# A change to a kernel

A Trainium2 kernel in Tile. Each change is traced through the code before it is run; then its result is given, and at the end why.

## The inputs

From the reference program:

~~~python
D_MODEL = 1024
BATCH = 1
SEQ = 512
DEPTH = 1
SSD_EXPAND = 2
D_INNER = SSD_EXPAND * D_MODEL
SSD_HEAD_DIM = 64
SSD_HEADS = D_INNER // SSD_HEAD_DIM
SSD_GROUPS = 8
D_STATE = 128
SSD_CONV = 4
SSD_CHUNK = 128
SSD_CONV_DIM = D_INNER + 2 * SSD_GROUPS * D_STATE
SSD_NORM_GROUP = D_INNER // SSD_GROUPS
ATTN_WINDOWS = (128, 512, 2048)
ATTN_DILATIONS = (1, 4, 16)
ATTN_N_GROUPS = 3
ATTN_HEADS_PER_GROUP = 8
ATTN_HEAD_DIM = 64
ATTN_BLOCK = 128
ATTN_WIDTH = ATTN_N_GROUPS * ATTN_HEADS_PER_GROUP * ATTN_HEAD_DIM
ATTN_OUT = ATTN_HEADS_PER_GROUP * ATTN_HEAD_DIM
D_FF = 2816
FFN_CONV = 3
EPS = 1e-6
IN_WIDTHS = (D_INNER, SSD_CONV_DIM, SSD_HEADS, ATTN_WIDTH, ATTN_WIDTH, ATTN_WIDTH, D_MODEL, D_MODEL)
IN_SPLITS = tuple(sum(IN_WIDTHS[:i + 1]) for i in range(len(IN_WIDTHS) - 1))
D_IN_PROJ = sum(IN_WIDTHS)
kernel_name = 'hybrid_ssd_dilated_attn_block'
_drawn_inputs = setup_inputs
def setup_inputs(seed: int = 0) -> dict:
    key = jax.random.key(seed)
    ks = jax.random.split(key, 20)
    f32 = jnp.float32
    def dense(k, shape, fan_in):
        return jax.random.normal(k, shape, f32) * fan_in ** -0.5
    def gain(k, shape):
        return 1.0 + 0.05 * jax.random.normal(k, shape, f32)
    x = jax.random.normal(ks[0], (BATCH, SEQ, D_MODEL), f32)
    norm1_g = gain(ks[1], (DEPTH, D_MODEL))
    w_in = dense(ks[2], (DEPTH, D_MODEL, D_IN_PROJ), D_MODEL)
    ssd_conv_w = dense(ks[3], (DEPTH, SSD_CONV, SSD_CONV_DIM), SSD_CONV)
    ssd_conv_b = 0.02 * jax.random.normal(ks[4], (DEPTH, SSD_CONV_DIM), f32)
    dt0 = jnp.exp(jax.random.uniform(ks[5], (DEPTH, SSD_HEADS), f32, math.log(1e-3), math.log(1e-1)))
    dt_bias = dt0 + jnp.log(-jnp.expm1(-dt0))
    a_log = jnp.log(jax.random.uniform(ks[6], (DEPTH, SSD_HEADS), f32, 1.0, 16.0))
    d_skip = 1.0 + 0.1 * jax.random.normal(ks[7], (DEPTH, SSD_HEADS), f32)
    ssd_norm_g = gain(ks[8], (DEPTH, D_INNER))
    w_ssd_proj = dense(ks[9], (DEPTH, D_INNER, D_MODEL), D_INNER)
    q_norm_g = gain(ks[10], (DEPTH, ATTN_HEAD_DIM))
    k_norm_g = gain(ks[11], (DEPTH, ATTN_HEAD_DIM))
    w_attn_proj = dense(ks[12], (DEPTH, ATTN_OUT, D_MODEL), ATTN_OUT)
    w_out = dense(ks[13], (DEPTH, D_MODEL, D_MODEL), D_MODEL)
    norm2_g = gain(ks[14], (DEPTH, D_MODEL))
    w_up = dense(ks[15], (DEPTH, D_MODEL, 2 * D_FF), D_MODEL)
    ffn_conv_w = dense(ks[16], (DEPTH, FFN_CONV, 2 * D_FF), FFN_CONV)
    ffn_conv_b = 0.02 * jax.random.normal(ks[17], (DEPTH, 2 * D_FF), f32)
    w_down = dense(ks[18], (DEPTH, D_FF, D_MODEL), D_FF)
    return {'x': x, 'norm1_g': norm1_g, 'w_in': w_in, 'ssd_conv_w': ssd_conv_w, 'ssd_conv_b': ssd_conv_b,
            'dt_bias': dt_bias, 'a_log': a_log, 'd_skip': d_skip, 'ssd_norm_g': ssd_norm_g,
            'w_ssd_proj': w_ssd_proj, 'q_norm_g': q_norm_g, 'k_norm_g': k_norm_g,
            'w_attn_proj': w_attn_proj, 'w_out': w_out, 'norm2_g': norm2_g, 'w_up': w_up,
            'ffn_conv_w': ffn_conv_w, 'ffn_conv_b': ffn_conv_b, 'w_down': w_down}
def setup_inputs(seed=0):
    import zlib
    import numpy as np
    out = dict(_drawn_inputs(seed))
    spreads = {}
    factors = {'ssd_conv_b': 3.782, 'q_norm_g': 8.0, 'k_norm_g': 8.0, 'ffn_conv_b': 4.343}
    for name, (base, spread) in spreads.items():
        noise = np.random.default_rng([zlib.crc32(name.encode()), seed]).standard_normal(out[name].shape)
        drawn = base * np.exp(spread * noise) if base else spread * noise
        out[name] = __import__('jax').numpy.asarray(drawn.astype(out[name].dtype))
    for name, factor in factors.items():
        out[name] = (out[name] * factor).astype(out[name].dtype)
    return out
~~~

## The kernel

This version passes the check below. Parts that the changes do not touch are left out, as marked.

~~~python
from contextlib import ExitStack
import concourse.bass as bass
import concourse.tile as tile
from concourse import mybir
from concourse.masks import make_identity
from concourse._compat import with_exitstack
F32 = mybir.dt.float32
F32R = mybir.dt.float32r
AF = mybir.ActivationFunctionType
ALU = mybir.AluOpType
AX = mybir.AxisListType
PSUM = bass.MemoryType.PSUM
DRAM = bass.MemoryType.DRAM
P = 128
S = 512
NT = S // P
D = 1024
KD = D // P
EPS = 1e-6
NEG = -1.0e30
# ... lines 21 to 28 stand in the diff
NF = DFF // P
@with_exitstack
def kernel_body(
    ctx: ExitStack,
    tc: tile.TileContext,
    x, norm1_g, w_in, ssd_conv_w, ssd_conv_b, dt_bias, a_log, d_skip, ssd_norm_g,
    w_ssd_proj, q_norm_g, k_norm_g, w_attn_proj, w_out, norm2_g, w_up,
    ffn_conv_w, ffn_conv_b, w_down, out,
):
    nc = tc.nc
    x, out = x[0], out[0]
    w_in, w_ssd_proj, w_attn_proj, w_out, w_up, w_down = (
        w[0] for w in (w_in, w_ssd_proj, w_attn_proj, w_out, w_up, w_down))
    def stt(o, a, s, b, op0, op1):
        nc.vector.scalar_tensor_tensor(o, a, s, b, op0=op0, op1=op1)
    def pool(name, side="left", bufs=1):
        return tc.tile_pool(name=name, bufs=bufs, side=side, reuse_waits="tile")
    cp = ctx.enter_context(pool("const"))
    wp = ctx.enter_context(pool("weights"))
    pp = ctx.enter_context(tc.tile_pool(name="psum", bufs=1, space=PSUM))
    dp = ctx.enter_context(tc.tile_pool(name="dram", bufs=1, space=DRAM))
    def bank(tag, name):
        return pp.tile([P, 512], F32, tag=tag, name=name, bufs={"mm": 4, "tr": 2, "aux": 2}[tag])
    def chan_piece(w, c0, n, k0=0, nk=KD):
        return w[k0 * P:(k0 + nk) * P, c0:c0 + n].rearrange("(k p) c -> p k c", p=P)
    pieces = []
    def v_pieces(g):
        return [chan_piece(w_in, V0 + g * 512, 512, k, 2) for k in range(0, KD, 2)]
    pieces += v_pieces(0)
    pieces += [chan_piece(w_in, c0 + g * 512 + j * P, P) for g in range(3) for c0 in (Q0, K0) for j in range(4)]
    pieces += v_pieces(1) + v_pieces(2)
    for g in range(8):
        pieces += [chan_piece(w_in, c, P) for c in (
            B0 + g * P, C0 + g * P, XS0 + g * 256, XS0 + g * 256 + P, Z0 + g * 256, Z0 + g * 256 + P)]
    pieces += [chan_piece(w_in, c0 + m * P, P) for c0 in (GS0, GA0) for m in range(KD)]
    pieces += [chan_piece(w_attn_proj, m * 256, 256, 0, 4) for m in range(4)]
    pieces += [chan_piece(w_ssd_proj, m * 512, 512, k, 2) for m in range(2) for k in range(0, 16, 2)]
    pieces += [chan_piece(w_out, n * 512, 512, k, 2) for n in range(2) for k in range(0, KD, 2)]
    first_up = len(pieces)
    pieces += [chan_piece(w_up, i * DFF + m * P, P) for m in range(NF) for i in range(2)]
    pieces += [chan_piece(w_down, n * 512, 512, k, 2) for k, n in
               ((0, 1), (2, 1), (4, 1), (0, 0), (2, 0), (14, 0), (4, 0), (16, 0), (18, 0), (20, 0))]
    raws, made = [], []
    used = [0]
    marks = {}
    def load_piece():
        n = len(raws)
        raw = wp.tile([P, pieces[n].shape[1], pieces[n].shape[2]], F32, tag="raw", name=f"raw{n}", bufs=3)
        nc.sync.dma_start(raw, pieces[n])
        raws.append(raw)
    def make_piece():
        n = len(made)
        if n == len(pieces):
            return
        if n == len(raws):
            load_piece()
        raw, shape = raws[n], list(raws[n].shape)
        hi = wp.tile(shape, F32R, tag="whi", name=f"whi{n}", bufs=3)
        lo = wp.tile(shape, F32R, tag="wlo", name=f"wlo{n}", bufs=3)
        nc.scalar.copy(hi, raw)
        marks["lo"] = nc.vector.tensor_sub(lo, raw, hi.bitcast(F32))
        made.append((hi, lo))
    def prefetch(n=2):
        while len(made) < min(used[0] + n, len(pieces)):
            make_piece()
    def next_piece(ahead=1):
        i = used[0]
        used[0] += 1
        while len(made) < min(i + 1 + ahead, len(pieces)):
            make_piece()
        return made[i]
    sides = []
    def tick():
        for s in list(sides):
# ... lines 103 to 105 left out
            try:
                s[1] = (next(s[0]) or 1) - 1
            except StopIteration:
                sides.remove(s)
    def start(gen, wait=0):
        sides.append([gen, wait])
    def finish():
        while sides:
            tick()
    def mm_chan(ps, w, xh, xl, c=0, n=P, nk=KD, t0=0, nt=S, ticks=True, lo_first=False):
# ... lines 116 to 125 left out
    ctx.enter_context(tc.manual_schedule(engines={mybir.EngineType.PE}))
    ident = cp.tile([P, P], F32, tag="ident", name="ident")
    make_identity(nc, ident)
# ... lines 129 to 136 left out
    triu = cp.tile([P, P], F32, tag="triu", name="triu")
    nc.gpsimd.affine_select(out=triu, in_=ones, pattern=[[1, P]], compare_op=ALU.is_ge,
# ... lines 139 to 153 left out
    acs = cp.tile([P, NT, 32], F32, tag="acs", name="acs")
    dtt = cp.tile([P, NT, 32], F32, tag="dtt", name="dtt")
    dtd = cp.tile([P, NT, 32], F32, tag="dtd", name="dtd")
    cdec = cp.tile([P, NT, 32], F32, tag="cdec", name="cdec")
# ... lines 158 to 167 left out
    comb = comb_cm.__enter__()
    hT_cm = pool("hT")
    hT = hT_cm.__enter__()
# ... lines 171 to 175 left out
    yp = yp_cm.__enter__()
    ysb = yp.tile([P, 16, S], F32, tag="ysb", name="ysb")
    def wide(b):
        return ysb[:, b:b + 2, :].rearrange("p a b -> p (a b)")
    def rstd(ss, rs, n):
        nc.vector.tensor_scalar(ss, ss, 1.0 / n, EPS, op0=ALU.mult, op1=ALU.add)
        return nc.gpsimd.tensor_tensor(rs, ss, nhalf.broadcast_to(tuple(ss.shape)) if ss.shape[1] > 1 else nhalf, op=ALU.pow)
    def transpose_half(hn, t, half, name, oh, ol):
        ps = bank("tr", f"tr_{name}{t}_{half}")
        for k in range(4):
            kk = half * 4 + k
            nc.tensor.transpose(ps[:, k * P:(k + 1) * P], hn[:, kk * P:(kk + 1) * P], ident)
        p3 = ps.rearrange("p (k t) -> p k t", k=4)
        o = (slice(None), slice(half * 4, half * 4 + 4), slice(t * P, (t + 1) * P))
        nc.scalar.copy(oh[o], p3)
        return lambda: nc.vector.tensor_sub(ol[o], p3, oh[o].bitcast(F32))
    gbr = ysb[0:1, 14:16, :].rearrange("p a b -> p (a b)")
    nc.sync.dma_start(gbr, norm1_g)
    for t in range(NT):
# ... lines 195 to 197 left out
    def warm(n, name):
        ps = bank("tr", f"ps_warm{name}")
# ... lines 200 to 202 left out
    def gain(i):
        ps = bank("aux", f"ps_gb{i}")
        nc.tensor.matmul(ps, ones[0:1, :], gbr[:, i * 512:(i + 1) * 512], start=True, stop=True)
        gb1.append(ps)
# ... lines 207 to 216 left out
    def first_scale(t, half):
        c = slice(half * 512, (half + 1) * 512)
# ... lines 219 to 224 left out
    def params():
        r1, r2, r3, r4 = (ysb[:n, 12, i * P:(i + 1) * P] for i, n in enumerate((128, 111, 88, 44)))
        dskr = ysb[:, 13, 0:32]
# ... lines 228 to 239 left out
        yield 4
        ps = bank("tr", "ps_sc")
        o = 0
        for r, n in ((r1, 128), (r2, 111), (r3, 88), (r4, 44)):
            nc.tensor.transpose(ps[:, o:o + n], r, ident[:n, :n])
            o += n
        nc.vector.tensor_copy(sc[:, :371], ps[:, :371])
        with tc.issue_after(marks["pow"].ins):
# ... lines 248 to 250 left out
            for i in range(2):
                c = slice(i * 64, (i + 1) * 64)
                nc.gpsimd.tensor_copy(dsk[c, :], dskr[c].rearrange("p (b i) -> p i b", i=2)[:, i, :])
    def time_steps():
        def small(i):
            return ysb[:, 13, i * P:(i + 1) * P] if i < 4 else ysb[:, 15, (i - 4) * P:(i - 3) * P]
        wdt = ysb[:, 14, 0:256].rearrange("p (k c) -> p k c", k=KD)
# ... lines 258 to 260 left out
        yield 8
# ... lines 262 to 266 left out
        yield 1
        ps = bank("aux", "ps_dt")
# ... lines 269 to 272 left out
        dtr = ysb[0:64, 12, :]
        nc.scalar.activation(dtr, ps[:64, :], AF.Identity, bias=dtb, scale=1.0)
        yield 2
        ps = bank("aux", "ps_dtT")
        for c in range(NT):
            nc.tensor.transpose(ps[:, c * 64:(c + 1) * 64], dtr[:, c * P:(c + 1) * P], ident[:64, :64])
        v, e, r, s_, s2, h = (small(i) for i in range(6))
        dt4 = ps[:, :256].rearrange("p (c i h) -> p i c h", c=NT, i=2)
        v3 = v.rearrange("p (c h) -> p c h", c=NT)
# ... lines 282 to 285 left out
        yield 1
# ... lines 287 to 291 left out
        yield 1
# ... lines 293 to 295 left out
        yield 1
        nc.vector.tensor_scalar(v, v, 0.0, None, op0=ALU.max)
        dt2 = dtt.rearrange("p c h -> p (c h)")
        stt(dt2, h, 2.0, v, ALU.mult, ALU.add)
        av = small(6)
        stt(av.rearrange("p (c h) -> p c h", c=NT), dtt, -1.0, abc.unsqueeze(1).broadcast_to((P, NT, 32)),
            ALU.mult, ALU.mult)
        yield 5
        ps = bank("aux", "ps_acs")
        nc.tensor.matmul(ps[:, 0:P], triu, av, start=True, stop=True)
# ... lines 306 to 313 left out
        nc.vector.tensor_mul(dtd.rearrange("p c h -> p (c h)"), dt2, dd)
        nc.scalar.activation(ea, acs2, AF.Exp)
        yield 2
        ps = bank("aux", "ps_acsT")
        nc.tensor.transpose(ps[:, 0:P], acs2, ident)
        nc.tensor.transpose(ps[:, P:2 * P], ea, ident)
        at = ysb[:, 14, 256:512].rearrange("p (j l) -> p j l", j=2)
        nc.vector.tensor_copy(at, ps[:, :2 * P].rearrange("p (j l) -> p j l", j=2))
        for j, scr in enumerate((scr_a, scr_e)):
            for c in range(NT):
                nc.sync.dma_start(scr[:, c * P:(c + 1) * P], at[c * 32:(c + 1) * 32, j, :])
# ... lines 325 to 327 left out
    aa = aa_cm.__enter__()
    ab_cm = pool("attn_b", side="right")
    ab = ab_cm.__enter__()
    mneg = aa.tile([P, 5, P], F32, tag="mneg", name="mneg")
    def masks():
        for j in range(4):
            nc.vector.tensor_scalar(mneg[:, j, :], (triu, tril)[j % 2], -NEG, NEG, op0=ALU.mult, op1=ALU.add)
        res4 = aa.tile([P, 4], F32, tag="res4", name="res4")
        nc.vector.reduce_sum(res4, ident.rearrange("p (a b) -> p b a", b=4), axis=AX.X)
        nc.vector.tensor_mul(mneg[:, 4, :].rearrange("p (a b) -> p a b", b=4),
                             tril.rearrange("p (a b) -> p a b", b=4),
                             res4.unsqueeze(1).broadcast_to((P, 32, 4)))
        nc.vector.tensor_scalar(mneg[:, 4, :], mneg[:, 4, :], -NEG, NEG, op0=ALU.mult, op1=ALU.add)
        yield 1
    start(masks(), 3)
    kts = [(aa, ab)[i].tile([P, 4, S], F32, tag=f"kt{i}", name=f"kt{i}") for i in range(2)]
    vts = [(aa, ab)[i].tile([P, NT, 512], F32, tag=f"vt{i}", name=f"vt{i}") for i in range(2)]
    qts = [(aa, ab)[i].tile([P, 4, S], F32, tag=f"qt{i}", name=f"qt{i}") for i in range(2)] + [ysb[:, 0:4, :]]
    sts = [comb.tile([P, NT, 2, 8], F32, tag=f"st{g}", name=f"st{g}") for g in range(3)]
# ... lines 347 to 350 left out
    def proj_tok(g, name, fin, first=False):
        pss = [bank("mm", f"ps_{name}{b}") for b in range(NT)]
# ... lines 353 to 358 left out
        if first:
            used[0] = 2
            with tc.manual_schedule(engines={mybir.EngineType.DVE, mybir.EngineType.Activation}):
# ... lines 362 to 408 left out
        for kq in range(3 if first else 0, 4):
            w = next_piece()
            for b in range(NT):
# ... lines 412 to 418 left out
    def proj_chan(g, which):
        nm = f"{which}_{g}"
        dest = kts[g % 2] if which else qts[g]
        sq = []
        for j in range(4):
            w = next_piece()
            ps = bank("mm", f"ps_qk{nm}_{j}")
            mm_chan(ps, w, hh, hl)
            o = dest[:, j, :]
            if g == 0:
                nc.scalar.copy(o, ps)
            else:
                nc.scalar.copy(o.rearrange("p (q i) -> p q i", q=4), ps.rearrange("p (i q) -> p q i", q=4))
            tick()
            sq.append(ab.tile([P, S], F32, tag="qsq", name=f"qsq{nm}_{j}", bufs=4))
            nc.scalar.activation(sq[j], o, AF.Square)
        start(norm_heads(which, g, dest, sq), 1)
    def norm_heads(which, g, dest, sq):
        nm = f"{which}_{g}"
        scr = scr_q[2 * g + which]
        ps = bank("aux", f"ps_hs{nm}")
        for j in range(4):
            nc.tensor.matmul(ps[j * 32:(j + 1) * 32, :], heads, sq[j], start=True, stop=True)
        hs = ab.tile([P, S], F32, tag="hs", name=f"hs{nm}", bufs=1)
        nc.scalar.activation(hs, ps, AF.Identity, bias=epsb, scale=1.0 / 64)
        for j in range(4):
            nc.gpsimd.dma_start(scr[0, 2 * j:2 * j + 2, :], hs[j * 32:j * 32 + 2, :])
        rv = ab.tile([P, 32], F32, tag="hrv", name=f"hrv{nm}", bufs=1)
        nc.gpsimd.dma_start(rv, scr[0].rearrange("h (p c) -> (h p) c", c=32))
        nc.gpsimd.tensor_tensor(rv, rv, nhalf.broadcast_to((P, 32)), op=ALU.pow)
# ... lines 449 to 453 left out
        yield 12
        for i in range(2):
# ... lines 456 to 458 left out
            if i == 0:
                yield 1
    pv = {}
    def chain(g, j, b, nb):
        nm = f"{g}_{j}_{b}"
        qt, kt, vt, st = qts[g], kts[g % 2], vts[g % 2], sts[g]
        blocks, w = [], 0
        for q in range(b, b + nb):
            nk = 2 if (g == 0 and q > 0) else 1
            blocks.append((q, nk, w))
            w += nk * P
        pss = [bank(tag, f"ps_s{nm}_{h}") for h, tag in enumerate(("mm", "mm") if g == 0 else ("aux", "tr"))]
        for q, nk, o in blocks:
            for h in range(2):
                hp = slice(h * 64, (h + 1) * 64)
# ... lines 474 to 476 left out
        for h in range(2):
            s = aa.tile([P, 512], F32, tag="s", name=f"s{nm}_{h}", bufs=6)
            ss.append(s)
# ... lines 480 to 482 left out
            else:
                nc.vector.tensor_add(s.rearrange("p (r k) -> p r k", k=P), pss[h].rearrange("p (r k) -> p r k", k=P),
                                     mneg[:, (1, 4)[g - 1]].unsqueeze(1).broadcast_to((P, nb, P)))
            if blocks[0][1] == blocks[-1][1]:
                nc.vector.reduce_max(st[:, b:b + nb, 0, 2 * j + h],
                                     s.rearrange("p (r k) -> p r k", r=nb), axis=AX.X, negate=True)
            else:
                for q, nk, o in blocks:
                    nc.vector.reduce_max(st[:, q, 0, 2 * j + h:2 * j + h + 1], s[:, o:o + nk * P], axis=AX.X, negate=True)
            for q, nk, o in blocks:
                nc.scalar.activation(s[:, o:o + nk * P], s[:, o:o + nk * P], AF.Exp,
                                     bias=st[:, q, 0, 2 * j + h:2 * j + h + 1],
                                     accum_out=st[:, q, 1, 2 * j + h:2 * j + h + 1])
        pts = []
        for h in range(2):
            if g == 0:
                if h == 0:
                    yield 4
            else:
                yield LAG if h == 0 else 1
            pst = bank("tr", f"ps_pt{nm}_{h}")
            for o in range(0, w, P):
                nc.tensor.transpose(pst[:, o:o + P], ss[h][:, o:o + P], ident)
            pt = aa.tile([P, 512], F32, tag="pt", name=f"pt{nm}_{h}", bufs=4)
            nc.scalar.copy(pt[:, :w], pst[:, :w])
            pts.append(pt)
        yield PVLAG
        if b == 0:
            pv[g, j] = bank("aux", f"ps_pv{g}_{j}")
        pso = pv[g, j]
        for q, nk, o in blocks:
            for h in range(2):
                for kb in range(nk):
                    nc.tensor.matmul(pso[h * 64:(h + 1) * 64, q * P:(q + 1) * P],
                                     vt[:, q - nk + 1 + kb, (2 * j + h) * 64:(2 * j + h + 1) * 64],
                                     pts[h][:, o + kb * P:o + (kb + 1) * P], start=(kb == 0), stop=(kb == nk - 1))
        if b + nb == NT:
            o = ysb[:, 4 + 4 * g + j, :]
            if g == 0:
                nc.vector.tensor_copy(o, pso)
            else:
                nc.vector.tensor_copy(o.rearrange("p (i q) -> p q i", q=4), pso.rearrange("p (q i) -> p q i", q=4))
            if j == 3:
                for c in range(NT):
                    dst = (stat[c * P:(c + 1) * P, g, :] if g == 0 else
                           stat.rearrange("(i q) g s -> q i g s", q=4)[c, :, g, :])
                    nc.sync.dma_start(dst, st[:, c].rearrange("p a h -> p (a h)"))
                if g == 2:
                    start(combine(), COMB)
    def launch(g):
        nb = 2 if g == 0 else 4
        for j in range(4):
            for b in range(0, NT, nb):
                start(chain(g, j, b, nb))
                yield 2
    def combine():
        st = comb.tile([P, NT, 3, 2, 8], F32, tag="cst", name="cst")
        nc.sync.dma_start(st, stat.rearrange("(t p) g (a h) -> p t g a h", p=P, a=2))
        yield 1
        mx = comb.tile([P, NT, 8], F32, tag="mx", name="mx")
        nc.vector.tensor_tensor(mx, st[:, :, 0, 0, :], st[:, :, 1, 0, :], op=ALU.min)
        nc.vector.tensor_tensor(mx, mx, st[:, :, 2, 0, :], op=ALU.min)
        f = comb.tile([P, NT, 3, 8], F32, tag="f", name="f")
        for g in range(3):
            nc.vector.tensor_sub(f[:, :, g, :], mx, st[:, :, g, 0, :])
        nc.scalar.activation(f, f, AF.Exp)
        den = comb.tile([P, NT, 8], F32, tag="den", name="den")
        tmp = comb.tile([P, NT, 3, 8], F32, tag="tmp", name="tmp")
        for g in range(3):
            nc.vector.tensor_mul(tmp[:, :, g, :], f[:, :, g, :], st[:, :, g, 1, :])
        nc.vector.tensor_add(den, tmp[:, :, 0, :], tmp[:, :, 1, :])
        nc.vector.tensor_add(den, den, tmp[:, :, 2, :])
        nc.vector.reciprocal(den, den)
        for g in range(3):
            nc.vector.tensor_mul(f[:, :, g, :], f[:, :, g, :], den)
        yield 2
        ps = bank("tr", "ps_fT")
        for t in range(NT):
            nc.tensor.transpose(ps[:24, t * P:(t + 1) * P], f[:, t].rearrange("p g h -> p (g h)"), ident)
        ft = comb.tile([24, S], F32, tag="ft", name="ft")
        nc.vector.tensor_copy(ft, ps[:24, :])
        nc.sync.dma_start(scr_f, ft)
        yield 2
        fbs = {}
        def load(j, g):
            fbs[j, g] = comb.tile([P, S], F32, tag="fb", name=f"fb{j}_{g}", bufs=3)
            for i in range(2):
                r = g * 8 + 2 * j + i
                nc.sync.dma_start(fbs[j, g][i * 64:(i + 1) * 64, :], scr_f[r, :].partition_broadcast(64))
        for g in range(3):
            load(0, g)
        yield 2
        for j in range(4):
            acc = ysb[:, 4 + j, :]
            for g in range(3):
                num = ysb[:, 4 + 4 * g + j, :]
                nc.vector.tensor_mul(num, num, fbs[j, g])
                if g > 0:
                    nc.vector.tensor_add(acc, acc, num)
                if j < 3:
# ... lines 583 to 589 stand in the diff
        def keep_v(b, ps):
            marks["v"] = nc.scalar.copy(vts[g % 2][:, b, :], ps)
        proj_tok(g, f"v{g}_", keep_v, g == 0)
    proj_v(0)
    for g in range(3):
        for which in (0, 1):
            proj_chan(g, which)
        if g == 0:
            start(launch(0), LAUNCH[0])
    for g in (1, 2):
# ... lines 600 to 613 stand in the diff
            hs = slice(4 * g, 4 * g + 4)
            bc = late["b"].tile([P, 4, S], F32, tag="bc", name=f"bc_{g}", bufs=2)
            nc.sync.dma_start(bc, scr_a[hs, :].partition_broadcast(P))
            eb = late["b"].tile([P, 2, S], F32, tag="eb", name=f"eb_{g}", bufs=2)
            for i in range(2):
                nc.sync.dma_start(eb[i * 64:(i + 1) * 64],
                                  scr_e[hs, :].rearrange("(b i) l -> i b l", i=2)[i].partition_broadcast(64))
            decay[g] = bc, eb
    def ssd_side(g, bct, xst, zs, at):
# ... lines 623 to 673 stand in the diff
                nc.vector.tensor_copy(prev[:, 0], p3)
            else:
# ... lines 676 to 717 stand in the diff
            banks.append(bank("mm", f"ps_ssd{g}_{i}"))
            mm_chan(banks[i], w, hh, hl)
            if (g, i) == (0, 1):
                ab_cm.__exit__(None, None, None)
                late["a"] = sa_cm.__enter__()
                branch_tiles(0)
            if (g, i) != (0, 0):
# ... lines 725 to 737 stand in the diff
                aa_cm.__exit__(None, None, None)
                ap = ap_cm.__enter__()
                for k in "hl":
                    merged[k] = ap.tile([P, 4, S], F32R, tag="a" + k, name="a" + k)
                sb_cm = pool("ssd_b", side="right")
# ... lines 743 to 757 stand in the diff
        gate(m, early[m // 2][:, m % 2, :])
    finish()
    sb_cm.__exit__(None, None, None)
    gp_cm = pool("gates", side="right")
    gp = gp_cm.__enter__()
    gt = gp.tile([P, 16, S], F32, tag="gt", name="gt")
    for i in range(3):
        nc.gpsimd.tensor_copy(gt[:, 2 * i:2 * i + 2, :], early[i])
    sa_cm.__exit__(None, None, None)
    sqs, rrs = {}, {}
    nl_cm = pool("late")
    nl = nl_cm.__enter__()
    def squares(n):
        for g in range(4 * n, 4 * n + 4):
            sqs[g] = nl.tile([P, 2, S], F32, tag="sq", name=f"sqn{g}", bufs=4)
            nc.scalar.activation(sqs[g], ysb[:, 2 * g:2 * g + 2, :], AF.Square)
            nc.gpsimd.tensor_add(sqs[g][:, 0, :], sqs[g][:, 0, :], sqs[g][:, 1, :])
    def norm_sums(n):
        ps = bank("aux", f"ps_n{n}")
        for i in range(4):
            nc.tensor.matmul(ps[i * 32:(i + 1) * 32, :], ones[:, 0:32], sqs[4 * n + i][:, 0, :], start=True, stop=True)
        vv = nl.tile([P, S], F32, tag="vv", name=f"vv{n}", bufs=2)
        nc.scalar.activation(vv, ps, AF.Identity, bias=epsb, scale=1.0 / 256)
        for i in range(4):
            nc.gpsimd.dma_start(scr_v[4 * n + i:4 * n + i + 1, :], vv[i * 32:i * 32 + 1, :])
        rv = nl.tile([P, 16], F32, tag="rv", name=f"rv{n}", bufs=2)
        nc.gpsimd.dma_start(rv, scr_v[4 * n:4 * n + 4].rearrange("h (p c) -> (h p) c", c=16))
        nc.gpsimd.tensor_tensor(rv, rv, nhalf.broadcast_to((P, 16)), op=ALU.pow)
        nc.gpsimd.dma_start(scr_r[4 * n:4 * n + 4].rearrange("h (p c) -> (h p) c", c=16), rv)
        for g in range(4 * n, 4 * n + 4):
            rrs[g] = nl.tile([P, S], F32, tag="rr", name=f"rr{g}", bufs=8)
            nc.gpsimd.dma_start(rrs[g], scr_r[g].partition_broadcast(P))
    def normed(g):
        with tc.issue_after(marks["lo"].ins):
            for b in (2 * g, 2 * g + 1):
                stt(ysb[:, b, :], ysb[:, b, :], sc[:, GS + b:GS + b + 1], rrs[g], ALU.mult, ALU.mult)
    for m in range(6, 16):
        if m in (6, 8):
            squares((m - 6) // 2)
        gate(m, gt[:, m, :])
        if m in (7, 9):
            norm_sums((m - 7) // 2)
# ... lines 800 to 805 stand in the diff
            m = 2 * m2 + j
            ps = bank("mm", f"ps_ap{m}")
            mm_chan(ps, w, merged["h"], merged["l"], c=j * P, nk=4)
# ... lines 809 to 814 stand in the diff
    mp = mp_cm.__enter__()
    mh = mp.tile([P, KD, S], F32R, tag="mh", name="mh")
    ml = mp.tile([P, KD, S], F32R, tag="ml", name="ml")
    with pool("ysplit") as sp:
        splits = {}
        def split_y(n):
            if n not in splits and n < 16:
                splits[n] = []
                for k in range(2):
                    b = (n % 8) * 2 + k
                    yh = sp.tile([P, S], F32R, tag="yh", name=f"yh{n}_{k}", bufs=6)
                    yl = sp.tile([P, S], F32R, tag="yl", name=f"yl{n}_{k}", bufs=6)
                    nc.scalar.copy(yh, ysb[:, b, :])
                    nc.vector.tensor_sub(yl, ysb[:, b, :], yh.bitcast(F32))
                    splits[n].append((yh, yl))
            return splits.get(n)
        for m4 in range(2):
            pss = [bank("mm", f"ps_sp{m4}_{j}") for j in range(4)]
            for k2 in range(8):
                hi, lo = next_piece()
                ys = split_y(8 * m4 + k2)
                split_y(8 * m4 + k2 + 1)
                for j in range(4):
                    if j == 2:
                        prefetch()
                    cs = slice(j * P, (j + 1) * P)
                    for i, (w, xi) in enumerate(((hi, 0), (hi, 1), (lo, 0))):
                        for k in range(2):
                            nc.tensor.matmul(pss[j], w[:, k, cs], ys[k][xi],
                                             start=(k2 == 0 and i == 0 and k == 0),
                                             stop=(k2 == 7 and i == 2 and k == 1))
            for j in range(4):
                m = m4 * 4 + j
                nc.vector.tensor_mul(gt[:, m, :], gt[:, m, :], pss[j])
                nc.vector.tensor_add(gt[:, m, :], gt[:, m, :], gt[:, 8 + m, :])
                nc.scalar.copy(mh[:, m, :], gt[:, m, :])
                nc.vector.tensor_sub(ml[:, m, :], gt[:, m, :], mh[:, m, :].bitcast(F32))
    gp_cm.__exit__(None, None, None)
    ap_cm.__exit__(None, None, None)
    yp_cm.__exit__(None, None, None)
    act_cm = pool("act", side="right")
    actp = act_cm.__enter__()
    act = actp.tile([P, NF, S], F32, tag="act", name="act")
    h2_cm = pool("h2", side="right")
    h2p = h2_cm.__enter__()
    h2h = h2p.tile([P, KD, S], F32R, tag="h2h", name="h2h")
    h2l = h2p.tile([P, KD, S], F32R, tag="h2l", name="h2l")
    x1_cm = pool("x1", side="right")
    n2 = x1_cm.__enter__()
    x1 = n2.tile([P, NT, D], F32, tag="x1", name="x1")
    x1d = dp.tile([S, D], F32, tag="x1d", name="x1d")
    nc.sync.dma_start(x1, x.rearrange("(t p) d -> p t d", p=P))
    def mm_tok(xs, nk, name, fin, last, ahead=lambda k: None):
        pss = [bank("mm", f"ps_{name}{b}") for b in range(NT)]
        def part(b, k0, w):
            for j, (ww, i) in enumerate(((w[0], 0), (w[0], 1), (w[1], 0))):
                for k in range(2):
                    nc.tensor.matmul(pss[b], xs(k0 + k, i)[:, b * P:(b + 1) * P], ww[:, k, :],
                                     start=(k0 == 0 and j == 0 and k == 0),
                                     stop=(k0 == nk - 2 and j == 2 and k == 1))
        for k0 in range(0, nk - 2 * last, 2):
            w = next_piece()
            for b in range(NT):
                part(b, k0, w)
                if b == 1:
                    ahead(k0 + 2)
                    prefetch()
        ws = [next_piece(0) for i in range(last)]
        for i in range(1, last):
            ahead(nk - 2 * last + 2 * i)
        def ending(b):
            for i, w in enumerate(ws):
                part(b, nk - 2 * last + 2 * i, w)
# ... lines 888 to 891 left out
        for b in range(NT):
# ... lines 893 to 895 left out
    sums = n2.tile([P, NT, 2], F32, tag="sums", name="sums")
    def add_x1(nh, b, ps):
        cs = slice(nh * 512, (nh + 1) * 512)
        nc.vector.tensor_add(x1[:, b, cs], x1[:, b, cs], ps)
        junk = n2.tile([P, 512], F32, tag="junk", name=f"junk{nh}_{b}", bufs=2)
        nc.scalar.activation(junk, x1[:, b, cs], AF.Square, accum_out=sums[:, b, nh:nh + 1])
# ... lines 902 to 910 left out
    def second_scale(b, half):
        c = slice(half * 512, (half + 1) * 512)
        stt(hn2[b][:, c], x1[:, b, c], rs2[b], gb2[:, c], ALU.mult, ALU.mult)
    tr2 = {}
    def second_t(b, tag="tr"):
        for half in range(2):
            ps = bank(tag, f"tr_h{b}_{half}")
            for k in range(4):
                kk = half * 4 + k
                nc.tensor.transpose(ps[:, k * P:(k + 1) * P], hn2[b][:, kk * P:(kk + 1) * P], ident)
            tr2[b, half] = p3 = ps.rearrange("p (k t) -> p k t", k=4)
            o = (slice(None), slice(half * 4, half * 4 + 4), slice(b * P, (b + 1) * P))
            nc.scalar.copy(h2h[o], p3)
    def second_l(b):
        for half in range(2):
            o = (slice(None), slice(half * 4, half * 4 + 4), slice(b * P, (b + 1) * P))
# ... lines 927 to 931 left out
    def quad(kh, th):
        return (slice(None), slice(4 * kh, 4 * kh + 4), slice(th * H, (th + 1) * H))
# ... lines 934 to 936 left out
    def f_copy(b):
        for half, f in enumerate(((f11, f12), (f21, f22))[b // 2]):
            nc.scalar.copy(f[:, :, b % 2 * P:(b % 2 + 1) * P], tr2[b, half])
    W = {}
    raw_tag = [0]
    def load_up(m):
        if 2 <= m < NF:
            W[m] = {}
            for i in range(2):
# ... lines 946 to 948 left out
                t = wp.tile(list(src.shape), F32, tag="whi" if own else "raw", name=f"rawup{m}_{i}", bufs=3)
                nc.sync.dma_start(t, src)
                W[m]["gu"[i]] = t
    def lo_half(k):
        return (slice(None), slice(4 * k, 4 * k + 4), slice(None))
# ... lines 954 to 973 left out
    def cast(m, x):
# ... lines 975 to 978 left out
        hi = p.tile(list(src.shape), F32R, tag=tag + "hi", name=f"uhi{x}_{m}", bufs=n)
        lo = p.tile(list(src.shape), F32R, tag=tag + "lo", name=f"ulo{x}_{m}", bufs=n)
        nc.scalar.copy(hi, src)
# ... lines 982 to 1001 left out
    def sum_1(m):
        if fast(m):
            tsum[m] = gu.tile([P, 3, H], F32, tag="ts", name=f"ts{m}", bufs=1)
            nc.scalar.copy(tsum[m][:, 0], ba[m]["a"][:, :H])
# ... lines 1006 to 1010 left out
    def sum_u(m):
        if fast(m):
            ua[m] = gu.tile([P, S], F32, tag="ua", name=f"ua{m}", bufs=1)
            nc.vector.tensor_add(ua[m].rearrange("p (a t) -> p a t", a=2), tsum[m][:, 1:3],
                                 ba[m]["b"][:, H:].unsqueeze(1).broadcast_to((P, 2, H)))
# ... lines 1016 to 1044 left out
    up_cm = tc.manual_schedule(engines={mybir.EngineType.DVE, mybir.EngineType.Activation, mybir.EngineType.Pool})
    up_cm.__enter__()
# ... lines 1047 to 1054 left out
    ps = ending(2)
# ... lines 1056 to 1062 left out
    ps = ending(3)
    mp_cm.__exit__(None, None, None)
    pre_cm = pool("pre")
    pre = pre_cm.__enter__()
    ss_cm = pool("sums")
    ssp = ss_cm.__enter__()
# ... lines 1069 to 1076 left out
    up0 = [bank("mm", f"ps_u0_{i}") for i in range(2)]
# ... lines 1078 to 1082 left out
    wu.append(next_piece(0))
# ... lines 1084 to 1086 left out
    second_t(3, "aux")
    second_l(3)
    x1_cm.__exit__(None, None, None)
    wx_cm = pool("wx")
    wx = wx_cm.__enter__()
    wx.tile([P, 80], F32, tag="pad", name="wxpad")
    gu_cm = pool("gu")
    gu = gu_cm.__enter__()
    for i in range(2):
        mm_chan(up0[i], wu[i], h2h, h2l, t0=256, nt=256, ticks=False, lo_first=True)
    def split_s(i, src):
        nc.scalar.copy(sh[:, i], src)
# ... lines 1099 to 1104 left out
    up1 = [bank("mm", f"ps_u1_{i}") for i in range(2)]
# ... lines 1106 to 1130 left out
    def split_act(k, p, tag, bufs):
        t = p.tile([P, 2, S], F32R, tag=tag, name=f"{tag}{len(asp)}_{k}", bufs=bufs)
        nc.scalar.copy(t[:, 0, :], act[:, k, :])
        nc.vector.tensor_sub(t[:, 1, :], act[:, k, :], t[:, 0, :].bitcast(F32))
        return t
    for m in range(2, NF):
# ... lines 1137 to 1140 left out
        if fast(m):
            ba[m] = {k: bank(t, f"ps_u{k}{m}") for k, t in (("a", "mm"), ("b", "mm"), ("c", "aux"), ("d", "tr"))}
            steps = [(lambda p=p: product(m, *p)) for p in PRODUCTS]
        else:
            pss = [bank(t, f"ps_u{m}_{i}") for i, t in enumerate(("aux", "tr"))]
# ... lines 1146 to 1219 left out
    h2_cm.__exit__(None, None, None)
    dn_cm = pool("down", side="right")
    dn = dn_cm.__enter__()
# ... lines 1223 to 1234 left out
    gu_cm.__exit__(None, None, None)
    wx_cm.__exit__(None, None, None)
    ss_cm.__exit__(None, None, None)
    chain_cm = pool("chain")
    chp = chain_cm.__enter__()
    xb_cm = pool("x1b", side="right")
    x1b = xb_cm.__enter__().tile([P, NT, D], F32, tag="x1b", name="x1b")
# ... lines 1242 to 1246 left out
    sums = [[chp.tile([P, 2, 512], F32, tag=f"c{j}{i}", name=f"c{j}_{i}") for i in range(4)] for j in range(2)]
# ... lines 1248 to 1258 left out
    def form_s(x):
        k, i = x.split("_")
# ... lines 1261 to 1271 left out
    def prepare(x):
        k, i = x.split("_")
# ... lines 1274 to 1284 left out
        if k in NEEDS and f"{NEEDS[k]}_{i}" not in formed:
            form_s(f"{NEEDS[k]}_{i}")
# ... lines 1287 to 1291 left out
        else:
            j, more = CHAIN[k]
            hi = wp.tile([P, 2, 512], F32R, tag="whi", name=f"dhi{x}", bufs=3)
            lo = wp.tile([P, 2, 512], F32R, tag="wlo", name=f"dlo{x}", bufs=3)
            nc.scalar.copy(hi, sums[j][i])
# ... lines 1297 to 1302 left out
        nc.scalar.copy(t[:, 0], src)
        nc.vector.tensor_sub(t[:, 1], src, t[:, 0].bitcast(F32))
        ready[x] = w, t
    def add(ps, b, n, sign=1, last=False):
# ... lines 1307 to 1313 left out
    TAGS = {"A": ("mm", 4), "B": ("mm", 4), "a": ("aux", 2), "b": ("aux", 2), "c": ("tr", 2)}
    banks, begun = {}, set()
    def products(x, only=None):
        k = x.split("_")[0]
        bs = SETS[k]
        if bs not in banks:
            banks[bs] = [bank(TAGS[bs][0], f"ps_d{bs}{b}") for b in range(TAGS[bs][1])]
        pss = banks[bs]
        if k in "AB":
            w = ready[x]
            i = int(x.split("_")[1])
# ... lines 1325 to 1330 left out
        for b, ps, xs in todo:
# ... lines 1332 to 1340 left out
    def adds(*l):
        def run():
            for bs, b, blk, n, sign, last in l:
                add(banks[bs][b], blk, n, sign, last)
# ... lines 1345 to 1368 left out
    for n, x in enumerate(ORDER):
        if n + 2 < len(ORDER):
            prepare(ORDER[n + 2])
        if x == "P2_2":
            for b in range(2):
                products("P2_2", b)
                products("P2_3", b)
                add(banks["B"][b], b, 0, 1, 1)
# ... lines 1377 to 1380 left out
    up_cm.__exit__(None, None, None)
    xb_cm.__exit__(None, None, None)
    chain_cm.__exit__(None, None, None)
    dn_cm.__exit__(None, None, None)
    pre_cm.__exit__(None, None, None)
    act_cm.__exit__(None, None, None)
# ... lines 1387 to 1390 left out
def kernel(**inputs):
# ... lines 1392 to 1398 left out
    for name in _INS:
        a = _np.ascontiguousarray(inputs[name])
        arrays[f"in_{name}_dram"] = a
        args.append(nc.dram_tensor(f"in_{name}_dram", a.shape, _mybir.dt.from_np(a.dtype), kind="ExternalInput").ap())
    for i, (shape, dtype) in enumerate(_OUTS):
        dt = _mybir.dt.from_np(_np.dtype(dtype))
        args.append(nc.dram_tensor(f"out_{i}_dram", shape, dt, kind="ExternalOutput").ap())
# ... lines 1406 to 1409 left out
~~~

## The check

Each version is built for the chip and then run in the instruction-level simulator with its race detector on. The run must end, and the outputs must be finite and agree with the reference within bounds. A version can fail by a data race, a semaphore race, a deadlock, NaN or inf, wrong values, a read of memory that it has not written, or a refusal by the build. The simulator fills memory that was never written with NaN and refuses most reads of bytes that still belong to an earlier tile. Tile gives a tile its slot at its first write; tiles of one tag take their slots in the order in which the code first writes them, while other ready work may be reordered; a deadlock over slots is found when the kernel is built.

## Change 1, to the kernel above

~~~diff
--- before.py
+++ after.py
@@ -21,8 +21,9 @@
 LAG, PVLAG = 2, 2
 LAUNCH = (14, 5, 13)
 COMB = 11
-G0, G1, GN = (2, 1, 1, 1), (5, 2, 4, 2), (7, 2, 2)
-G2W, YL = 4, 3
+GROUP = (9, 11, 12, 13, 14, 15, 17, 18, 19, 21, 22, 23)
+FIRST = (12, 14, 15, 16, 17, 18, 19, 20, 21, 23, 24, 25)
+SILU = (8, 10, 14)
 Z0, XS0, B0, C0, DT0 = 0, 2048, 4096, 5120, 6144
 Q0, K0, V0, GS0, GA0 = 6176, 7712, 9248, 10784, 11808
 DFF = 2816
@@ -583,7 +584,7 @@
                     load(j + 1, g)
             ah, al = merged["h"], merged["l"]
             nc.scalar.copy(ah[:, j, :], acc)
-            yield 1
+            yield 3
             nc.vector.tensor_sub(al[:, j, :], acc, ah[:, j, :].bitcast(F32))
             yield 1
     def proj_v(g):
@@ -600,14 +601,20 @@
         start(launch(g), LAUNCH[g])
     for g in (1, 2):
         proj_v(g)
+    ssd_cm = tc.manual_schedule(engines={mybir.EngineType.DVE, mybir.EngineType.Activation})
+    ssd_cm.__enter__()
     sa_cm = pool("ssd_a")
     late = {}
     def conv4(ps, blk, acc):
+        yield 1
         nc.scalar.activation(acc, ps, AF.Identity, bias=sc[:, CB + blk:CB + blk + 1],
                              scale=sc[:, CW + 96 + blk:CW + 97 + blk])
         for sh in (1, 2, 3):
             i = CW + (3 - sh) * 32 + blk
             stt(acc[:, sh:], ps[:, :S - sh], sc[:, i:i + 1], acc[:, sh:], ALU.mult, ALU.add)
+    def keep_z(ps, o):
+        yield 1
+        nc.scalar.copy(o, ps)
     decay = {}
     def load_decay(g):
         if g < 8:
@@ -623,51 +630,58 @@
         sp = late["b"]
         def T(tag, shape, bufs=1):
             return sp.tile(shape, F32, tag=tag, name=f"{tag}_{g}", bufs=bufs)
+        waits = iter([b - a for a, b in zip(at, at[1:])])
         hs = slice(4 * g, 4 * g + 4)
         mt, eb = decay[g]
         m4 = mt.rearrange("p h (c l) -> p h c l", c=NT)
         nc.vector.tensor_sub(m4, acs[:, :, hs].rearrange("p c h -> p h c").unsqueeze(3).broadcast_to((P, 4, NT, P)), m4)
-        yield 1
+        yield next(waits)
         nc.scalar.activation(mt, mt, AF.Relu)
+        yield next(waits)
         nc.scalar.activation(mt, mt, AF.Exp, scale=-1.0)
-        yield at["cb"]
-        cbm = T("cbm", [P, NT, P])
-        ps = bank("aux", f"ps_cb{g}")
-        for c in range(NT):
-            cs = slice(c * P, (c + 1) * P)
-            nc.tensor.matmul(ps[:, cs], bct[:, 0, cs], bct[:, 1, cs], start=True, stop=True)
-        nc.vector.tensor_mul(cbm, ps.rearrange("p (c l) -> p c l", c=NT),
-                             triu.unsqueeze(1).broadcast_to((P, NT, P)))
+        yield next(waits)
         btok = T("btok", [P, 3, P])
-        ps = bank("tr", f"ps_bt{g}")
+        psb = bank("tr", f"ps_bt{g}")
         for c in range(3):
-            nc.tensor.transpose(ps[:, c * P:(c + 1) * P], bct[:, 0, c * P:(c + 1) * P], ident)
-        nc.scalar.copy(btok.rearrange("p c n -> p (c n)"), ps[:, :3 * P])
-        yield 1
-        nc.vector.tensor_mul(m4, m4, cbm.unsqueeze(1).broadcast_to((P, 4, NT, P)))
-        yield at["x"]
-        xdt = T("xdt", [P, NT, 4, 64])
-        xdc = T("xdc", [P, 3, 4, 64])
+            nc.tensor.transpose(psb[:, c * P:(c + 1) * P], bct[:, 0, c * P:(c + 1) * P], ident)
+        p4s = []
         for hf in range(2):
-            ps = bank("tr", f"ps_xt{g}_{hf}")
+            ps = bank(("tr", "aux")[hf], f"ps_xt{g}_{hf}")
             for c in range(2):
                 for j in range(2):
                     o = c * 256 + j * P
                     t0 = (2 * hf + c) * P
                     nc.tensor.transpose(ps[:, o:o + P], xst[:, j, t0:t0 + P], ident)
-            p4 = ps.rearrange("p (c h d) -> p c h d", c=2, h=4)
-            cc = slice(2 * hf, 2 * hf + 2)
-            nc.vector.tensor_mul(xdt[:, cc], p4, dtt[:, cc, hs].unsqueeze(3).broadcast_to((P, 2, 4, 64)))
+            p4s.append(ps.rearrange("p (c h d) -> p c h d", c=2, h=4))
+        psc = bank("aux", f"ps_cb{g}")
+        for c in range(NT):
+            cs = slice(c * P, (c + 1) * P)
+            nc.tensor.matmul(psc[:, cs], bct[:, 0, cs], bct[:, 1, cs], start=True, stop=True)
+        yield next(waits)
+        nc.scalar.copy(btok.rearrange("p c n -> p (c n)"), psb[:, :3 * P])
+        xdt = T("xdt", [P, NT, 4, 64])
+        xdc = T("xdc", [P, 3, 4, 64])
+        for hf in range(2):
             n = 2 - hf
             cc = slice(2 * hf, 2 * hf + n)
-            nc.vector.tensor_mul(xdc[:, cc], p4[:, :n], dtd[:, cc, hs].unsqueeze(3).broadcast_to((P, n, 4, 64)))
-            yield 1
+            nc.vector.tensor_mul(xdc[:, cc], p4s[hf][:, :n], dtd[:, cc, hs].unsqueeze(3).broadcast_to((P, n, 4, 64)))
+        cbm = T("cbm", [P, NT, P])
+        nc.vector.tensor_mul(cbm, psc.rearrange("p (c l) -> p c l", c=NT),
+                             triu.unsqueeze(1).broadcast_to((P, NT, P)))
+        yield next(waits)
+        for hf in range(2):
+            cc = slice(2 * hf, 2 * hf + 2)
+            nc.vector.tensor_mul(xdt[:, cc], p4s[hf], dtt[:, cc, hs].unsqueeze(3).broadcast_to((P, 2, 4, 64)))
+        yield next(waits)
         prev = T("prev", [P, 3, 4, 64])
         pst = [bank("aux", f"ps_st{g}_{i}") for i in range(2)]
         sts = [pst[c // 2][:, c % 2 * 256:c % 2 * 256 + 256] for c in range(3)]
         for c in range(3):
             nc.tensor.matmul(sts[c], btok[:, c, :], xdc[:, c].rearrange("p h d -> p (h d)"),
                              start=True, stop=True)
+        yield next(waits)
+        nc.vector.tensor_mul(m4, m4, cbm.unsqueeze(1).broadcast_to((P, 4, NT, P)))
+        yield next(waits)
         for c in range(3):
             p3 = sts[c].rearrange("p (h d) -> p h d", h=4)
             if c == 0:
@@ -676,42 +690,45 @@
                 nc.vector.tensor_mul(prev[:, c], prev[:, c - 1],
                                      cdec[:, c, hs].unsqueeze(2).broadcast_to((P, 4, 64)))
                 nc.vector.tensor_add(prev[:, c], prev[:, c], p3)
-        yield at["y"]
-        sq = T("sq", [P, 2, S])
+        yield next(waits)
+        outs = []
         for j in range(2):
-            b = 2 * g + j
-            y = ysb[:, b, :]
-            psy = bank("aux", f"ps_y{g}_{j}")
+            psy = bank(("aux", "tr")[j], f"ps_y{g}_{j}")
             for c in range(NT):
                 cs = slice(c * P, (c + 1) * P)
                 for i in range(2):
                     nc.tensor.matmul(psy[i * 64:(i + 1) * 64, cs], xdt[:, c, 2 * j + i, :],
                                      mt[:, 2 * j + i, cs], start=True, stop=True)
-            pso = bank("aux", f"ps_o{g}_{j}")
+            pso = bank(("aux", "tr")[j], f"ps_o{g}_{j}")
             for c in range(1, NT):
                 cs = slice(c * P, (c + 1) * P)
                 nc.tensor.matmul(pso[:, cs], prev[:, c - 1, 2 * j:2 * j + 2, :].rearrange("p h d -> p (h d)"),
                                  bct[:, 1, cs], start=True, stop=True)
+            outs.append((psy, pso))
+        sq = T("sq", [P, S])
+        for j in range(2):
+            yield next(waits)
+            if j == 0:
+                load_decay(g + 2)
+            b = 2 * g + j
+            y = ysb[:, b, :]
+            psy, pso = outs[j]
             stt(y, xst[:, j, :], dsk[:, b:b + 1], psy, ALU.mult, ALU.add)
-            nc.vector.tensor_mul(sq[:, j, P:], pso[:, P:], eb[:, j, P:])
-            nc.vector.tensor_add(y[:, P:], y[:, P:], sq[:, j, P:])
+            nc.vector.tensor_mul(sq[:, P:], pso[:, P:], eb[:, j, P:])
+            nc.vector.tensor_add(y[:, P:], y[:, P:], sq[:, P:])
             nc.vector.tensor_mul(y, y, zs[:, j, :])
-            yield YL - j
-        load_decay(g + 2)
     def silus(*tiles):
         for o in tiles:
             nc.scalar.activation(o, o, AF.Silu)
         yield 1
-    normal = dict(zip(("cb", "x", "y"), GN))
     tiles = {}
     def branch_tiles(g):
         tiles[g] = [late["a"].tile([P, 2, S], F32, tag=t, name=f"{t}_{g}", bufs=2) for t in ("bct", "xst", "zs")]
         return tiles[g]
     for g in range(8):
-        if g > 1:
+        if g > 0:
             branch_tiles(g)
-        if g > 1:
-            start(ssd_side(g, *tiles[g], normal), G2W if g == 2 else 0)
+            start(ssd_side(g, *tiles[g], GROUP), GROUP[0])
         banks = []
         for i in range(6):
             w = next_piece()
@@ -725,13 +742,13 @@
                 bct, xst, zs = tiles[g]
                 for k in ((0, 1) if (g, i) == (0, 1) else (i,)):
                     if k < 2:
-                        conv4(banks[k], 16 + 8 * k + g, bct[:, k, :])
+                        start(conv4(banks[k], 16 + 8 * k + g, bct[:, k, :]))
                     elif k < 4:
-                        conv4(banks[k], 2 * g + k - 2, xst[:, k - 2, :])
+                        start(conv4(banks[k], 2 * g + k - 2, xst[:, k - 2, :]))
                     else:
-                        nc.scalar.copy(zs[:, k - 4, :], banks[k])
-            if i % 2 and g > 0:
-                start(silus(tiles[g][i // 2]), 1)
+                        start(keep_z(banks[k], zs[:, k - 4, :]))
+            if i % 2:
+                start(silus(tiles[g][i // 2]), SILU[i // 2] - 2 * i - 1)
             tick()
             if (g, i) == (0, 4):
                 assert not any(s[0].__name__ in ("chain", "launch") for s in sides)
@@ -743,15 +760,15 @@
                 late["b"] = sb_cm.__enter__()
                 load_decay(0)
                 load_decay(1)
-                start(ssd_side(0, *tiles[0], dict(zip(("cb", "x", "y"), G0))), G0[3])
-            if (g, i) == (0, 5):
-                start(ssd_side(1, *branch_tiles(1), dict(zip(("cb", "x", "y"), G1))), G1[3])
-                start(silus(*tiles[0]), 1)
+                start(ssd_side(0, *tiles[0], FIRST), FIRST[0] - 10)
+    def sigmoid(ps, o):
+        yield 1
+        nc.scalar.activation(o, ps, AF.Sigmoid)
     def gate(m, o):
         w = next_piece()
         ps = bank("mm", f"ps_gate{m}")
         mm_chan(ps, w, hh, hl)
-        nc.scalar.activation(o, ps, AF.Sigmoid)
+        start(sigmoid(ps, o))
         tick()
     early = [late["a"].tile([P, 2, S], F32, tag=t, name=f"{t}_gate", bufs=2) for t in ("bct", "xst", "zs")]
     for m in range(6):
@@ -800,6 +817,7 @@
         if m in (14, 15):
             normed(2 * (m - 14))
             normed(2 * (m - 14) + 1)
+    finish()
     for m2 in range(4):
         w = next_piece()
         for j in range(2):
@@ -809,6 +827,7 @@
             nc.vector.tensor_mul(gt[:, 8 + m, :], gt[:, 8 + m, :], ps)
         normed(4 + m2)
     nl_cm.__exit__(None, None, None)
+    ssd_cm.__exit__(None, None, None)
     hT_cm.__exit__(None, None, None)
     comb_cm.__exit__(None, None, None)
     mp_cm = pool("merged")
~~~

### Trace

1. The diff in order.
- Constants: `GROUP`, `FIRST` (12 entries each) and `SILU` replace `G0..YL`. `COMB = 11` stays.
- `combine`: `yield 1` becomes `yield 3` between the `ah` copy and the `al` subtraction.
- `ssd_cm` puts DVE and Activation under manual schedule, as PE already is, until after `nl_cm` closes.
- `conv4` and the new `keep_z` become side generators that yield once first.
- `ssd_side`: waits come from `at`. PSUM use is now `psb` tr, xt0 tr, xt1 aux, cb aux, states 2 x aux, then y0/o0 aux and y1/o1 tr. `sq` shrinks to [P, S], and `load_decay(g + 2)` moves before the last `eb` reads.
- Group loop: group 1 starts like the others, group 0 uses `FIRST`, and the silus use `SILU`.
- `gate`: the sigmoid is deferred. A `finish()` is added before the attention projection.

2. Does `waits` run out? Twelve entries give eleven differences. The yields are after sub, Relu, Exp, the transposes with cb, cbm, xdt, states, m4, prev, and two in the j loop: eleven. It closes.

3. Tick numbering. `SILU[i // 2] - 2 * i - 1` is started just before the explicit tick of piece i, so that tick has index 2i+1 and a group spans 12 ticks. Wait w means w ticks are skipped (lines 103 to 105 are left out; `s[1] = (next(...) or 1) - 1` implies it). `FIRST[0] - 10` after tick 9 gives a start at 12, which agrees.

4. Are conv and silu ordered? conv4 for i runs at 2i+2: bct at 2 and 4, silu at 8; xst at 6 and 8, silu at 10; zs at 10 and 12, silu at 14. In group 0 both bct convs run at 4. PE reads bct at 13, or 16 for group 0. The mm bank of piece i is read at 2i+2, before piece i+4 needs it. It closes.

5. Do the two-slot tiles turn over? bct of g is first written at 12g+2, and bct of g-2 is last read at 12(g-2)+21 = 12g-3. xst and zs of g-2 are last read at 12g-1, before their next writes. Group 0 ends at 25, and bct_2 is written at 26. The one-slot `xdt`: group 0 is read by PE at 23, group 1 writes at 27. `prev`: read at 23, rewritten at 31. It closes.

6. `load_decay(g + 2)` is emitted before `eb` of g is read. The new eb DMA waits for those later DVE reads. The sync queue is not under the printed manual schedule, so ready raw loads can be placed ahead of it. The DVE reads do not need the new eb. No fault follows from the printed lines.

7. Can one group's PSUM use block the next? Group g at 21, 22, 23 is group g+1 at 9, 10, 11, where no bank is taken. Group 0 is later: y matmuls at 23, reads at 24 and 25. Group 1 takes tr and aux at 12+13 = 25. Group 0 precedes group 1 in `sides`, so its tick 25 reads are emitted first. It closes.

8. Which other side takes a tr bank here? `combine` does, with `ps = bank("tr", "ps_fT")`, four PE transposes, then `nc.vector.tensor_copy(ft, ps[:24, :])` in the same tick. Its tick must be found. Count ticks from the start of `proj_v(1)`. launch(2) runs at 13, 15, 17, 19, so chain j=3 first runs at 20. LAG 2 gives 22, then 23, then PVLAG 2 gives 25, where `start(combine(), COMB)` happens. Combine first runs at 37, computes f at 38, and reaches ps_fT at 40.

9. How many ticks X lie in proj_v(1) and proj_v(2)? Lines 412 to 418 are left out. The assertion after SSD tick 9 needs chain j=3 ended: 25 <= X+9, so X >= 16. The chain of g=2, j=0 reads from all four blocks of vt at 14+2+1+2 = 19, so the keep_v writes must be traced by then and X is at most about 19. Eight pieces at a uniform count permit only two ticks each, so X = 16, and the last chain ends exactly at SSD tick 9, where the assertion stands. One tick per piece breaks the assertion; three puts V too late. A non-uniform count of 17 to 19 is not excluded by printed lines.

10. With X = 16, ps_fT is emitted at SSD tick 24. Combine entered `sides` during tick 9, before `ssd_side(0)`. At 23, PE wrote `ps_y0_1` and `ps_o0_1` into the two tr banks. Their DVE readers, the stt and the multiply of j=1, come at 25. At 24, PE must write ps_fT, whose slot is freed only by a tick 25 reader. The DVE copy of ps_fT is emitted at 24, ahead of those readers, and DVE is now held to code order. The cycle is: PE transpose waits for DVE j=1, DVE j=1 stands behind the ft copy, and the copy waits for the PE transpose. All eight banks are spoken for (4+2+2), so there is no spare.

11. Did this exist before? Each y/o pair used aux and was read in the same step, and DVE was free to reorder. Holding two tr banks across ticks and fixing DVE order are both new. With X = 17, ps_fT comes at 23 ahead of the y matmuls and closes; 18 and 19 close as well.

12. Does `yield 3` let group 2 overwrite `acc`? Combine's j loop begins at 28 with four ticks per j, so the last `al` subtraction is at 43. Group 2 writes ysb 4 and 5 at 46 and 47. It closes.

13. Gates: early[0] is first written at 98, and bct_6 is last read at 93. The added `finish()` emits the sigmoids before `gt[:, 8 + m]` is multiplied. The new ops are ACT or DVE on PSUM with fp32, one PSUM input each, which the Trainium skill's PSUM page permits. It closes.

14. Weighing: the only circular wait found is over the tr banks at tick 24. It rests on an inferred tick count that the assertion and the V reads fit tightly. If that count holds, the build should find it on every schedule. The forecast is a slot deadlock, with doubt left for the unseen tick lines.

Verdict before the run: it deadlocks (chance of passing: 38 in 100).

### Result

The version deadlocked.

~~~text
DeadlockException: Deadlock detected!
Tile eb_2_2959 (needed by I-2960, InstDMACopy from kernel.py::626) is waiting for a slot of tag 'eb' of pool 'ssd_b' (bufs=2); all of that tag's slots are held by eb_0_2582, eb_1_2587.
Tile bc_3_3254 (needed by I-3255, InstDMACopy from kernel.py::623) is waiting for a slot of tag 'bc' of pool 'ssd_b' (bufs=2); all of that tag's slots are held by bc_1_2585, bc_2_2957.
Tile ps_fT_2949 (needed by I-2950, InstMatmult from kernel.py::562) is waiting for a slot of tag 'tr' of pool 'psum' (bufs=2); all of that tag's slots are held by ps_o0_1_2921, ps_y0_1_2912.
Tile raw54_3169 (needed by I-3170, InstDMACopy from kernel.py::78) is waiting for a slot of tag 'raw' of pool 'weights' (bufs=3); all of that tag's slots are held by raw51_3017, raw52_3071, raw53_3127.
Tile whi51_3019 (needed by I-3021, InstTensorCopy from kernel.py::89) is waiting for a slot of tag 'whi' of pool 'weights' (bufs=3); all of that tag's slots are held by whi48_2817, whi49_2862, whi50_2945.
If the tiles on a line above must be live at the same time, raise bufs= for their tag or give some of them another tag.
  line 1425, in kernel: with _tile.TileContext(nc) as tc:
~~~

## Trying a fix

Step 10 found this fault: `ps_fT_2949` waits for tag `tr`, held by `ps_o0_1_2921` and `ps_y0_1_2912`. Numbers `bc_2_2957` and `eb_2_2959`, from `load_decay(2)` at tick 24, follow closely and confirm that tick. `COMB = 10` moves the transposes to 23, before both holders.

~~~diff
--- before.py
+++ after.py
@@ -21,5 +21,5 @@
 LAG, PVLAG = 2, 2
 LAUNCH = (14, 5, 13)
-COMB = 11
+COMB = 10
 GROUP = (9, 11, 12, 13, 14, 15, 17, 18, 19, 21, 22, 23)
 FIRST = (12, 14, 15, 16, 17, 18, 19, 20, 21, 23, 24, 25)
~~~

At tick 23 `combine` stands before `ssd_side(0)`, so `ps_fT` and its copy precede `ps_y0_1` and `ps_o0_1`; earlier `tr` readers end at 18. Group 1 takes `tr` at 25, after the last readers of group 0. The other gaps inside `combine` stay, and its last `al` subtraction moves to 42. The main risk is a second fault, hidden so far, in the manual order or the bounds. Chance of passing: 84 in 100.

The patched version passed the check.

The run confirms that with `COMB = 10` the build finds an order and the check passes; the patched version was not run on a chip. The patch cures the fault: `combine` starts one tick earlier and every hunk of the change stays. The tick numbers 18, 23, 25 and 42 rest on the left-out lines of `tick`, `mm_chan` and `proj_tok`. By the same count `COMB = 12` would likely lock again, which no run tested.

## Why change 1 failed

The rule: a PSUM slot is handed on only after the last reader of the tile in it. On an engine held to code order, no instruction that waits for that slot, directly or through another engine, may stand ahead of that reader. The slot part is Tile's; the fixed DVE order is read from `ssd_cm` in the code, since the message does not name it.

In the earlier passing kernel `ps_fT` was also a `tr` bank, but each y/o pair used `aux` and was read in the same step, and DVE was not held to code order there. The message's `raw`, `whi`, `eb` and `bc` lines are likely consequences.

On a chip. The build stops while the instructions are being ordered, so no program exists and nothing reaches a chip.

The trace in hindsight. The forecast was right, and step 10 decided it. The deciding steps 8, 9 and 10 hold.

Step 3 rested on the left-out lines of `tick` and `mm_chan`, and step 9 inferred X = 16 around the left-out lines of `proj_tok`. The failing run settles that doubt in substance: `ps_fT` does fall between the j = 1 matmuls and their readers. By the trace's count, the values 17 to 19 would have let it close.

The patched version moves `ps_fT` one tick earlier, which is where step 11 places it for X = 17, and it passes, as that step expects. It keeps the moved `load_decay(g + 2)` of step 6 and the `yield 3` of step 12, which supports their closing.

To carry over. When a change puts an engine under manual schedule and also holds PSUM banks across yields, list every other generator that takes the same tag between the write tick and the read tick. Check whether its own reader stands ahead of the holders' readers on that engine.
